# A change to a kernel

A Trainium2 kernel in Tile. Each change is traced through the code before it is run; then its result is given, and at the end why.

## The inputs

From the reference program:

~~~python
D_MODEL = 1024
BATCH = 1
SEQ = 1024
DEPTH = 1
DEC_BATCH = 8
DEC_SEQ = 16
PAST_LEN = 1024
CHUNK = 64
M_HEADS = 4
M_HEAD_DIM = 128
M_WIDTH = M_HEADS * M_HEAD_DIM
CONV_WIDTH = 4
A_HEADS = 8
A_HEAD_DIM = 64
A_WIDTH = A_HEADS * A_HEAD_DIM
BAND_CHUNKS = 8
WINDOW = BAND_CHUNKS * CHUNK
REL_CLIP = 128
N_REL = 2 * REL_CLIP + 1
EPS = 1e-6
IN_WIDTHS = (M_WIDTH, M_WIDTH, M_WIDTH, M_WIDTH, M_WIDTH, M_HEADS, M_HEADS,
             A_WIDTH, A_WIDTH, A_WIDTH, A_WIDTH, D_MODEL, D_MODEL)
D_IN = sum(IN_WIDTHS)
F_GATE_OFFSET = sum(IN_WIDTHS[:6])
kernel_name = "hybrid_mlstm_chunkband_stream_step"
_first_inputs = setup_inputs
_narrow_inputs = setup_inputs
~~~

The reference program's inputs, by name, type and shape:

~~~text
x_prompt: float32 [1, 1024, 1024]
x_sample: float32 [8, 16, 1024]
state_mlstm_C: float32 [1, 8, 4, 128, 128]
state_mlstm_n: float32 [1, 8, 4, 128]
state_mlstm_m: float32 [1, 8, 4]
state_mlstm_conv: float32 [1, 8, 3, 1024]
cache_attn_k: float32 [1, 8, 512, 8, 64]
cache_attn_v: float32 [1, 8, 512, 8, 64]
norm_g: float32 [1, 1024]
w_in: float32 [1, 1024, 6664]
b_in: float32 [1, 6664]
conv_w: float32 [1, 4, 1024]
conv_b: float32 [1, 1024]
m_head_g: float32 [1, 4, 128]
q_norm_g: float32 [1, 64]
k_norm_g: float32 [1, 64]
rel_bias: float32 [1, 8, 257]
w_bm: float32 [1, 512, 1024]
w_ba: float32 [1, 512, 1024]
w_out: float32 [1, 1024, 1024]
~~~

## The kernel

This version passes the check below. Parts that the changes do not touch are left out, as marked.

~~~python
from contextlib import ExitStack
import concourse.bass as bass
import concourse.tile as tile
from concourse import mybir
F32 = mybir.dt.float32
F32R = mybir.dt.float32r
I32 = mybir.dt.int32
AF = mybir.ActivationFunctionType
ALU = mybir.AluOpType
AX = mybir.AxisListType
PSUM = bass.MemoryType.PSUM
P = 128
NT = 9
NPT = 8
T = NT * P
TP = NPT * P
KD = 8
CH = 384
NCH = 3
NB = 8
TS = 16
EPS = 1e-6
BIG = 1e30
KSC = float(P ** -0.5)
HF = T // 2
HC = HF // 2
KH = KD // 2
def emit(tc, a, o, ctx):
    nc = tc.nc
    pe, dve, act, pool, sp = nc.tensor, nc.vector, nc.scalar, nc.gpsimd, nc.sync
    mm = pe.matmul
    def open_pool(name, bufs=1, side=None, space=None):
        es = ExitStack()
        kw = {"name": name, "bufs": bufs, "reuse_waits": "tile"}
        if side:
            kw["side"] = side
        if space is not None:
            kw["space"] = space
        return es, es.enter_context(tc.tile_pool(**kw))
    def keep(*args, **kw):
        es, p = open_pool(*args, **kw)
        ctx.enter_context(es)
        return p
    def rowb(ap, n):
        return bass.AP(tensor=ap.tensor, offset=ap.offset, ap=[[0, P], [1, n]])
    def f(ap):
        return ap.bitcast(F32)
    cp = keep("const", side="left")
    hp = keep("hT", side="left")
    dram = ctx.enter_context(tc.tile_pool(name="scratch", bufs=1, space=bass.MemoryType.DRAM))
    o_sc = dram.tile([4, P, T], F32, name="o_sc")
    g_sc = dram.tile([4, P, T], F32, name="g_sc")
    u_sc = dram.tile([8, P, T], F32, name="u_sc")
    qk_sc = dram.tile([8, P, T], F32, name="qk_sc")
# ... lines 55 to 57 left out
    tg_sc = dram.tile([16, P, T], F32, name="tg_sc")
    M_sc = dram.tile([36, P], F32, name="M_sc")
    dec_sc = dram.tile([64], F32, name="dec_sc")
    h_sc = dram.tile([2, P, KH, HF], F32, name="h_sc")
# ... lines 62 to 64 left out
    eps = cp.tile([P, 1], F32, name="eps")
    dve.memset(eps, EPS)
    ident = cp.tile([P, P], F32, name="ident")
    bn = cp.tile([P, 44], F32, name="bn")
    bh = cp.tile([P, 44], F32, name="bh")
    gqk = cp.tile([P, 2], F32, name="gqk")
    TOK = cp.tile([P, 4, 36], F32, name="TOK")
    DEC = cp.tile([P, 64], F32, name="DEC")
    G = cp.tile([P, 2, 36], F32, name="G")
    def consts():
        sp.dma_start(ident, a["ident"])
        sp.dma_start(bn, a["bn"])
        sp.dma_start(gqk, a["gqk"])
        dve.tensor_scalar(out=bh, in0=bn, scalar1=0.5, scalar2=None, op0=ALU.mult)
        dve.tensor_scalar(out=gqk[:, 0:1], in0=gqk[:, 0:1], scalar1=0.125, scalar2=None, op0=ALU.mult)
    def newton(y, v, t):
        dve.tensor_tensor(out=t, in0=y, in1=y, op=ALU.mult)
        dve.scalar_tensor_tensor(out=t, in0=t, scalar=-0.5, in1=v, op0=ALU.mult, op1=ALU.mult)
        dve.scalar_tensor_tensor(out=y, in0=t, scalar=1.5, in1=y, op0=ALU.add, op1=ALU.mult)
    def rsqrt(y, v, t):
        dve.tensor_scalar(out=y.bitcast(I32), in0=v.bitcast(I32), scalar1=-0.5, scalar2=1597463007.0, op0=ALU.mult, op1=ALU.add)
        for _ in range(3):
            newton(y, v, t)
    h1 = [hp.tile([P, KH, HF], F32R, name=f"h1_{q}") for q in ("hi", "lo")]
    h2 = [hp.tile([P, KH, T], F32R, name=f"h2_{q}") for q in ("hi", "lo")]
    def hcols(k, c0, c1):
        if not isinstance(k, slice) and k >= KH:
            return [t_[:, k - KH, c0:c1] for t_ in h2]
        if c1 <= HF:
            return [t_[:, k, c0:c1] for t_ in h1]
        assert c0 >= HF
        return [t_[:, k, c0 - HF:c1 - HF] for t_ in h21]
    def split(hi, lo, raw, eng=dve):
        act.activation(out=hi, in_=raw, func=AF.Copy)
        eng.tensor_tensor(out=lo, in0=raw, in1=f(hi), op=ALU.subtract)
    def mm3(ps, lhs, rhs, first, last):
        mm(ps, lhs[0], rhs[0], start=first, stop=False)
        mm(ps, lhs[0], rhs[1], start=False, stop=False)
        mm(ps, lhs[1], rhs[0], start=False, stop=last)
    def h_rhs(k, c):
        return hcols(k, c * HC, (c + 1) * HC)
    def hs(k, i):
# ... lines 107 to 117 stand in the diff
    gr = x0.tile([1, 1024], F32, tag="xt", name="gr", bufs=3)
    sp.dma_start(gr, a["norm_g"])
    gb = px0.tile([P, 1024], F32, name="gb", bufs=1)
    for _ in range(4):
# ... lines 122 to 127 stand in the diff
        if i == 0:
            consts()
        sq = x0.tile([P, 1024], F32, name="sq", bufs=1)
        st = x0.tile([P, 4], F32, name="st", bufs=3)
        ss, v, r, tt = (st[:, q:q + 1] for q in range(4))
        act.activation(out=sq, in_=xt, func=AF.Square, accum_out=ss)
        dve.tensor_scalar(out=v, in0=ss, scalar1=1.0 / 1024, scalar2=EPS, op0=ALU.mult, op1=ALU.add)
        act.activation(out=r, in_=v, func=AF.Ln)
        act.activation(out=r, in_=r, func=AF.Exp, scale=-0.5)
# ... lines 137 to 143 stand in the diff
            px = px0.tile([P, 512], F32, name="px", bufs=4)
# ... lines 145 to 151 stand in the diff
                split(mid[0], mid[1], px)
                for r_ in range(2):
                    pool.tensor_copy(out=h1[r_][:, :, c0:c0 + n1], in_=mid[r_][:, :, 0:n1])
# ... lines 155 to 197 stand in the diff
        if u == 0:
            dve.tensor_tensor(out=G[:, :, 4 * i:4 * i + 4], in0=ps[:, 256:264].rearrange("p (s h) -> p s h", s=2),
                              in1=bv[:, 256:264].rearrange("p (s h) -> p s h", s=2), op=ALU.add)
        elif u >= 2 and i >= 4:
            vd, r0 = (o["vp"], (i - 4) * P) if i < NPT else (o["vs"], 0)
            sp.dma_start(vd[r0:r0 + P, (u - 2) * 256:(u - 1) * 256], vt.rearrange("p h d -> p (h d)"))
    wts = None
    for i in range(NT):
        prenorm(i)
# ... lines 207 to 419 stand in the diff
        pe.transpose(pg[0:36, P:2 * P], G[:, 1, :], ident)
        IF = gscr(36, 2, P)
        dve.tensor_copy(out=IF.rearrange("p s t -> p (s t)"), in_=pg[0:36, 0:2 * P])
        I, Fg = IF[:, 0, :], IF[:, 1, :]
        rs = gscr(36, 2, P)
        sp.dma_start(rs, a["resets"])
        m0 = gscr(36, NB)
        sp.dma_start(m0[32:36, :], a["m0"])
        t1, bb, aa, A = gscr(36, P), gscr(36, P), gscr(36, P), gscr(36, P)
        ws, we, bd = gscr(36, P), gscr(36, P), gscr(36, P)
        act.activation(out=t1, in_=Fg, func=AF.Abs)
        act.activation(out=t1, in_=t1, func=AF.Exp, scale=-1.0)
        act.activation(out=t1, in_=t1, func=AF.Ln, bias=ones[0:36, 0:1])
        dve.scalar_tensor_tensor(out=t1, in0=Fg, scalar=0.0, in1=t1, op0=ALU.min, op1=ALU.subtract)
        dve.tensor_tensor_scan(out=bb, data0=rs[:, 0, :], data1=t1, initial=0.0, op0=ALU.mult, op1=ALU.add)
        dve.tensor_tensor(out=aa, in0=I, in1=bb, op=ALU.subtract)
        dve.tensor_tensor_scan(out=A, data0=rs[:, 1, :], data1=aa, initial=0.0, op0=ALU.add, op1=ALU.max)
        pg = pp.tile([P, 512], F32, tag="mK", name="pg")
        pe.transpose(pg[0:1, 0:36], bb[:, P - 1:P], ident[0:36, 0:36])
        pe.transpose(pg[0:1, 64:100], A[:, P - 1:P], ident[0:36, 0:36])
        ba = gscr(1, 2, 32)
        dve.tensor_copy(out=ba, in_=pg[0:1, 0:128].rearrange("p (s x) -> p s x", s=2)[:, :, 0:32])
        mr = gscr(1, 4, 32)
# ... lines 443 to 451 left out
        dve.tensor_tensor(out=mr[:, 3, :], in0=mr[:, 1, :], in1=mr[:, 2, :], op=ALU.subtract)
        act.activation(out=mr[:, 3, :], in_=mr[:, 3, :], func=AF.Exp)
# ... lines 454 to 456 left out
        ml = gscr(36, 2)
        dve.tensor_copy(out=ml[0:32, :], in_=pg[0:32, 128:130])
        sl = slice(32, 36)
        v3 = lambda t_: t_[sl, :].rearrange("p (b t) -> p b t", b=NB)
        msl = gscr(36, 3, NB)
# ... lines 462 to 464 left out
        dve.tensor_tensor(out=msl[sl, 2, :], in0=m0[sl, :], in1=msl[sl, 0, :], op=ALU.subtract)
        act.activation(out=msl[sl, 2, :], in_=msl[sl, 2, :], func=AF.Exp)
        sp.dma_start(dec_sc[32:64].rearrange("(h b) -> h b", h=4), msl[sl, 2, :])
        sp.dma_start(DEC, rowb(dec_sc, 64))
        pr = slice(0, 32)
# ... lines 470 to 472 left out
        dve.tensor_scalar(out=ws[pr, :], in0=A[pr, :], scalar1=ml[pr, 0:1], scalar2=-1.0, op0=ALU.subtract, op1=ALU.mult)
        dve.tensor_tensor(out=v3(ws), in0=m0b, in1=v3(A), op=ALU.subtract)
        dve.tensor_scalar(out=we[pr, :], in0=aa[pr, :], scalar1=ml[pr, 1:2], scalar2=None, op0=ALU.subtract)
        dve.tensor_tensor(out=v3(we), in0=v3(aa), in1=msl[sl, 0, :].unsqueeze(2).to_broadcast([4, NB, TS]), op=ALU.subtract)
        dve.tensor_tensor(out=bd, in0=bb, in1=A, op=ALU.add)
        act.activation(out=ws, in_=ws, func=AF.Exp)
        act.activation(out=we, in_=we, func=AF.Exp)
        act.activation(out=bd, in_=bd, func=AF.Exp, scale=-1.0)
        sp.dma_start(M_sc, A)
        pg = pp.tile([P, 512], F32, tag="mK", name="pg")
        for q, x in enumerate((aa, ws, we, bd)):
# ... lines 484 to 489 stand in the diff
    sp.dma_start(cb, a["conv_b"])
    mg = m1.tile([P, 4], F32, name="mg", bufs=1)
    sp.dma_start(mg, a["m_head_g"])
    for t_ in (cw, cb, mg):
        pool.tensor_scalar(out=t_, in0=t_, scalar1=0.5, scalar2=1.0, op0=ALU.mult, op1=ALU.mult)
    UW = 3 + TP + NB * (TS + 3)
    def conv_part(nt, out):
        u = m1.tile([P, UW], F32, tag="u", name="u", bufs=2)
        us = u[:, 3 + TP:].rearrange("p (b x) -> p b x", b=NB)
        pool.memset(u[:, 0:3], 0.0)
        sp.dma_start(us[:, :, 0:3], a["convst"][nt])
        sp.dma_start(u[:, 3:3 + TP], u_sc[nt][:, 0:TP])
        sp.dma_start(us[:, :, 3:], u_sc[nt][:, TP:T].rearrange("p (b t) -> p b t", b=NB))
# ... lines 503 to 505 left out
        for dst, tap in ((out[:, :TP], lambda j: u[:, j:j + TP]), (cs, lambda j: us[:, :, j:j + TS])):
            act.activation(out=dst, in_=tap(0), func=AF.Identity, scale=cw[:, nt, 0:1], bias=cb[:, nt:nt + 1])
            for j in range(1, 4):
                dve.scalar_tensor_tensor(out=dst, in0=tap(j), scalar=cw[:, nt, j:j + 1], in1=dst, op0=ALU.mult, op1=ALU.add)
        sg = m1.tile([P, T], F32, tag="sg", name="sg", bufs=1)
        act.activation(out=sg, in_=out, func=AF.Tanh)
        dve.scalar_tensor_tensor(out=out, in0=sg, scalar=1.0, in1=out, op0=ALU.add, op1=ALU.mult)
    def head_inputs(h):
        qT = m1.tile([P, T], F32, tag="qT", name="qT")
        kT = m1.tile([P, T], F32, tag="kT", name="kT")
# ... lines 516 to 522 stand in the diff
    sp.dma_start(cmask, a["cmask"])
    bsel = m2.tile([P, NB], F32, name="bsel", bufs=1)
    sp.dma_start(bsel, a["bsel"])
    QPm = m2.tile([P, 4, 48], F32, name="QPm", bufs=1)
    pool.memset(QPm, 0.0)
    def mlstm_head(h, qT, kT):
        Mb = m2.tile([P, NT, P], F32, tag="Mb", name="Mb", bufs=1)
        sp.dma_start(Mb, bass.AP(tensor=M_sc.tensor, offset=M_sc[h].offset, ap=[[0, P], [4 * P, NT], [1, P]]))
# ... lines 531 to 537 left out
        def state(g):
# ... lines 539 to 541 left out
            pk = pp.tile([P, 512], F32, tag="mK", name="mK")
            kw = m2.tile([P, 3, P], F32, tag="kw", name="kw")
            for c in range(3):
                i = 3 * g + c
                pe.transpose(pk[:, c * P:(c + 1) * P], kT[:, i * P:(i + 1) * P], ident)
            for c in range(3):
                act.activation(out=kw[:, c, :], in_=pk[:, c * P:(c + 1) * P], func=AF.Copy, scale=tk(2, 3 * g + c))
            pd = pp.tile([P, 512], F32, tag="mD", name="mD")
            n = min(3, NPT - 3 * g)
            for c in range(n):
                mm(pd[:, c * 129:(c + 1) * 129], kw[:, c, :], V1[:, c, :], start=True, stop=True)
            for c in range(n):
# ... lines 554 to 556 left out
                else:
                    dve.scalar_tensor_tensor(out=C[:, i, :], in0=C[:, i - 1, :], scalar=DEC[:, 4 * i + h:4 * i + h + 1],
                                             in1=pd[:, c * 129:(c + 1) * 129], op0=ALU.mult, op1=ALU.add)
# ... lines 560 to 573 left out
        def outs(g):
# ... lines 575 to 601 left out
            for c in range(3):
                i = 3 * g + c
                s = slice(c * 129, (c + 1) * 129)
                if i == 0:
                    act.activation(out=num[:, c, :], in_=pa[:, s], func=AF.Copy)
                else:
                    act.activation(out=num[:, c, :], in_=pb[:, s], func=AF.Copy, scale=tk(1, i))
            c0 = 1 if g == 0 else 0
            n_ = num[:, c0:, :].rearrange("p c v -> p (c v)")
            dve.tensor_tensor(out=n_, in0=pa[:, c0 * 129:387], in1=n_, op=ALU.add)
            sc = m2.tile([P, 24], F32, tag="sc", name="sc")
            den, inv, ss, v, y, t = (sc[:, 3 * q:3 * q + 3] for q in range(6))
            bd = TOK[:, 3, :].rearrange("p (i h) -> p i h", h=4)[:, 3 * g:3 * g + 3, h]
            dve.tensor_tensor(out=den, in0=num[:, :, 128], in1=bd, op=ALU.max)
            dve.scalar_tensor_tensor(out=den, in0=num[:, :, 128], scalar=-1.0, in1=den, op0=ALU.mult, op1=ALU.max)
            dve.reciprocal(out=inv, in_=den)
            hh = num[:, :, 0:128]
            dve.tensor_tensor(out=hh, in0=hh, in1=inv.unsqueeze(2).to_broadcast([P, 3, P]), op=ALU.mult)
            sq = m2.tile([P, 3, P], F32, tag="msq", name="msq", bufs=1)
            pool.tensor_tensor(out=sq, in0=hh, in1=hh, op=ALU.mult)
            dve.tensor_reduce(out=ss, in_=sq, op=ALU.add, axis=AX.X)
            dve.tensor_scalar(out=v, in0=ss, scalar1=1.0 / P, scalar2=EPS, op0=ALU.mult, op1=ALU.add)
            rsqrt(y, v, t)
            pool.tensor_tensor(out=hh, in0=hh, in1=y.unsqueeze(2).to_broadcast([P, 3, P]), op=ALU.mult)
            ph = pp.tile([P, 512], F32, tag="mH", name="mH")
            for c in range(3):
                pe.transpose(ph[:, c * P:(c + 1) * P], num[:, c, 0:128], ident)
            dve.scalar_tensor_tensor(out=gt, in0=ph[:, :CH], scalar=mg[:, h:h + 1], in1=gt, op0=ALU.mult, op1=ALU.mult)
# ... lines 630 to 636 left out
        sample_state(kw)
    for h in range(4):
        nxt = head_inputs(h + 1) if h < 3 else None
        mlstm_head(h, *prev)
        prev = nxt
        for _ in range(2):
            j = gates.pop(0)
            feature_tile(load_nt(a["wn"][20 + j], eng=pool), h_rhs, g_evac(j), n=HC)
    esPS.close()
    esM2.close()
    esM1.close()
    esB, bp_ = open_pool("attnP", bufs=2, side="right")
    esA, ap_ = open_pool("attn", bufs=2, side="right")
    esS, spl = open_pool("attnS", bufs=1, side="right")
    esPS, pp = open_pool("pA", bufs=1, space=PSUM)
    bm = spl.tile([P, P], F32, name="bm")
    sp.dma_start(bm, a["blockmask"])
    sel = spl.tile([P, 64], F32, name="sel")
    sp.dma_start(sel, a["sel"])
    def softmax(pS, nk, bias):
        pt = ap_.tile([P, 640], F32, tag="prob", name="prob")
        mx = ap_.tile([P, 4], F32, tag="mx", name="mx", bufs=4)
        view = pt[:, :nk]
        if len(pS.shape) == 3:
            view = view.rearrange("p (a b) -> p a b", a=pS.shape[1])
        dve.tensor_tensor_reduce(out=view, in0=pS, in1=bias, scale=1.0, scalar=-3e38, op0=ALU.add, op1=ALU.max,
                                 accum_out=mx[:, 0:1])
        dve.tensor_scalar(out=mx[:, 1:2], in0=mx[:, 0:1], scalar1=-1.0, scalar2=None, op0=ALU.mult)
        act.activation(out=pt[:, :nk], in_=pt[:, :nk], func=AF.Exp, bias=mx[:, 1:2], accum_out=mx[:, 2:3])
        dve.reciprocal(out=mx[:, 3:4], in_=mx[:, 2:3])
        pool.tensor_scalar(out=pt[:, :nk], in0=pt[:, :nk], scalar1=mx[:, 3:4], scalar2=1.0, op0=ALU.mult, op1=ALU.mult)
        return pt
    def transposed(pt, nb):
        pT = pp.tile([P, 1024], F32, tag="pT", name="pT")
# ... lines 671 to 675 left out
    def parts_of(src, half):
        raw = spl.tile([P, 512], F32, tag="raw", name="raw", bufs=3)
        for x in range(2):
            sp.dma_start(raw[64 * x:64 * x + 64, :], src[:, half * 512:half * 512 + 512])
        return raw
    def load_q(p, half):
        for j in range(2):
            raw = parts_of(qk_sc[p][64 * j:64 * j + 64], half)
            Qh[p, j, half] = bp_.tile([P, 512], F32R, tag=f"qh{j}{half}", name="q_hi", bufs=1)
            Ql[p, j, half] = bp_.tile([P, 512], F32R, tag=f"ql{j}{half}", name="q_lo", bufs=1)
            split(Qh[p, j, half], Ql[p, j, half], raw, pool)
    def load_kv(p):
        for half in range(2):
            for j in range(2):
                raw = parts_of(qk_sc[4 + p][64 * j:64 * j + 64], half)
                if not half:
                    Kst[p, j] = bp_.tile([P, TP], F32R, tag=f"K{j}", name="Kst", bufs=2)
                k_ = Kst[p, j][:, half * 512:half * 512 + 512]
# ... lines 694 to 697 left out
            vr = spl.tile([P, 512], F32, tag="raw", name="vraw", bufs=3)
# ... lines 699 to 705 left out
            BI[p, j] = bp_.tile([P, 640], F32, tag=f"bias{j}", name="bias", bufs=1)
# ... lines 707 to 733 left out
    def attend(p, i):
# ... lines 735 to 743 left out
        nk = nb * P
        probs = []
        for j in range(2):
# ... lines 747 to 749 left out
            parts = [(0, nk)] if nb < 5 else [(0, 320), (1, 320)]
# ... lines 751 to 766 left out
        for pr, t_ in probs:
# ... lines 768 to 770 left out
            src, st = transposed(pr, nb)
# ... lines 772 to 804 left out
    def sample(p):
# ... lines 806 to 816 left out
        for j in range(2):
# ... lines 818 to 822 left out
            for u in range(2):
                kr.append(spl.tile([P, 2, 512], F32, tag="kvr", name="kr", bufs=3))
# ... lines 825 to 835 left out
            for u in range(2):
                vr.append(spl.tile([P, 4, 4, 64], F32, tag="kvr", name="vr", bufs=3))
# ... lines 838 to 842 left out
            src, st = transposed(pr, 5)
# ... lines 844 to 866 left out
        px = pp.tile([P, 512], F32, tag="pv", name="px", bufs=2)
# ... lines 868 to 878 left out
    def chunk(c, w, rhs_of, evac, nk=KD):
        ps = pmain.tile([P, 512], F32, tag="pm", name="pm")
# ... lines 881 to 884 left out
    def tile_work():
        p = 0
        while p < 4 or gates:
            if p < 4 and (not p or all((p - 1, i) in done for i in range(6))):
                w = load_nt(a["wn"][16 + p], eng=pool)
                ev = silu_evac(16 + p, lambda c: za[:, c * HC:(c + 1) * HC])
# ... lines 891 to 909 left out
    def load_ops(src, k0):
        for c in range(4):
            for kk in range(0, 4, 2):
                s = slice(c * HC, (c + 1) * HC)
                raw = spl.tile([P, 1024], F32, tag="kvr", name="raw", bufs=3)[:, 0:2 * HC].rearrange("p (k t) -> p k t", k=2)
# ... lines 915 to 919 left out
    def um_evac(j):
        def ev(c, ps):
            s = slice(c * HC, (c + 1) * HC)
            t_ = stg.tile([P, HC], F32, tag="wqr", name="tm", bufs=4)
            sp.dma_start(t_, tg_sc[j][:, s])
            dve.scalar_tensor_tensor(out=t_, in0=t_, scalar=1.0, in1=ps, op0=ALU.add, op1=ALU.mult)
            act.dma_start(sm_sc[j][:, s], t_)
        return ev
    def run_line():
# ... lines 929 to 936 left out
        for _ in range(30):
            next(work["tiles"], None)
        line.now += 12000
        while True:
            while len(live) < 2 and queue:
                live.append(queue.pop(0))
            moved = False
            for th in live[:] + samples[:1]:
                n0 = line.now
                if next(th, "end") == "end":
                    if th in live:
                        live.remove(th)
# ... lines 949 to 958 left out
            if "tiles" in work:
                r = next(work["tiles"], "end")
# ... lines 961 to 966 left out
            if not did and not work and ums is not None:
                if next(ums, "end") == "end":
# ... lines 969 to 971 left out
                did = True
            if not did:
                if not live and not samples and not work and ums is None:
                    break
                line.now += 100
    run_line()
    load_ops(o_sc, 4)
    esPS.close()
# ... lines 980 to 985 stand in the diff
    x_lo = fp.tile([P, KD, T], F32R, name="x_lo", bufs=1)
    for j in range(8):
        sa = fp.tile([P, 2 * T], F32, tag="sa", name="sa")
        sm, ta = sa[:, 0:T], sa[:, T:2 * T]
        sp.dma_start(sm, sm_sc[j])
        sp.dma_start(ta, tg_sc[8 + j])
        def ev_a(c, ps):
            s = slice(c * CH, (c + 1) * CH)
            dve.scalar_tensor_tensor(out=ta[:, s], in0=ta[:, s], scalar=1.0, in1=ps, op0=ALU.add, op1=ALU.mult)
            pool.tensor_tensor(out=sm[:, s], in0=sm[:, s], in1=ta[:, s], op=ALU.add)
            split(x_hi[:, j, s], x_lo[:, j, s], sm[:, s])
        feature_tile(load_nt(a["wba"][j], 4), lambda k, c: hcols(4 + k, c * CH, (c + 1) * CH), ev_a, 4, pp, "pu")
    def x_rhs(k, c):
        s = slice(c * CH, (c + 1) * CH)
        return x_hi[:, k, s], x_lo[:, k, s]
    for e in range(8):
        def ev(c, ps):
            xr = stg.tile([P, CH], F32, tag="wqr", name="xr", bufs=4).rearrange("p (i t) -> p i t", i=3)
            sp.dma_start(xr, a["xT"][3 * c:3 * c + 3, :, e, :].rearrange("i p t -> p i t"))
            dve.scalar_tensor_tensor(out=xr, in0=ps.rearrange("p (i t) -> p i t", i=3), scalar=0.5, in1=xr, op0=ALU.mult, op1=ALU.add)
            act.dma_start(o["y"][e][:, c * CH:(c + 1) * CH], xr.rearrange("p i t -> p (i t)"))
        feature_tile(load_nt(a["wout"][e]), x_rhs, ev, KD, pp, "pu")
    esPS.close()
    esF.close()
def layout(x):
# ... lines 1011 to 1015 left out
    d["xT"] = c(xa.reshape(NT, P, KD, P).transpose(0, 3, 2, 1))
    w = x["w_in"][0].reshape(KD, P, 6664).transpose(1, 0, 2)
# ... lines 1018 to 1024 left out
    def cols(*rng):
        return c(np.concatenate([w[:, :, s:s + n] for s, n in rng], 2)), np.concatenate([b[s:s + n] for s, n in rng])
    vs = [cols((off["mv"], 256), (off["mi"], 8)), cols((off["mv"] + 256, 256)), cols((off["av"], 256)), cols((off["av"] + 256, 256))]
# ... lines 1028 to 1042 left out
    d["gqk"] = c(np.stack([np.tile(x[n][0], 2) for n in ("q_norm_g", "k_norm_g")], 1))
# ... lines 1044 to 1066 left out
    first = np.where(np.arange(36)[:, None] < 32, t[None, :] == 0, t[None, :] % TS == 0)
# ... lines 1068 to 1100 left out
~~~

## The check

Each version is built for the chip and then run in the instruction-level simulator with its race detector on. The run must end, and the outputs must be finite and agree with the reference within bounds. A version can fail by a data race, a semaphore race, a deadlock, NaN or inf, wrong values, a read of memory that it has not written, or a refusal by the build. The simulator fills memory that was never written with NaN and refuses most reads of bytes that still belong to an earlier tile. Tile gives a tile its slot at its first write; tiles of one tag take their slots in the order in which the code first writes them, while other ready work may be reordered; a deadlock over slots is found when the kernel is built. The race detector takes semaphore waits and drains, with what follows from them, as order. Queue order serves between TensorE's matmuls and transposes, except in the row-tile case below; on another engine it does not order a compute instruction's write after an earlier compute instruction's read, whatever the distance. It also counts as data races, when nothing orders them, two engines on one PSUM bank and 32-partition quadrant, reads included; two matmuls from different row tiles of one tiling mode into one bank and quadrant; and two Pool instructions in which different Q7 cores both read or both write the same 16 partitions, the cores being counted from each operand's start partition. A wait on an engine's compute instruction covers its earlier compute instructions. Most reads of SBUF or PSUM bytes last written under another tensor's name are refused, padding included.

## Change 1, to the kernel above

~~~diff
--- before.py
+++ after.py
@@ -107,11 +107,12 @@
         if k < KH and i == 4:
             return [t_[:, k, :] for t_ in mid]
         return hcols(k, i * P, (i + 1) * P)
+    wp = keep("wts", side="left")
+    esH, hq = open_pool("h21a", side="left")
+    h21 = [hq.tile([P, KH, HF], F32R, name=f"h21_{q}") for q in ("hi", "lo")]
     esS, sp_ = open_pool("sums", side="right")
-    S_hi = [sp_.tile([P, KH, HF], F32R, name=f"S{r}_hi") for r in range(1, 5)]
-    S_lo = [sp_.tile([P, KH, HF], F32R, name=f"S{r}_lo") for r in range(1, 5)]
-    esH, hq = open_pool("h21a", side="right")
-    h21 = [hq.tile([P, KH, HF], F32R, name=f"h21_{q}") for q in ("hi", "lo")]
+    S = {r: [sp_.tile([P, KH, HF], F32R, name=f"S{r}_{q}") for q in ("hi", "lo")] for r in range(1, 4)}
+    pmain = keep("pmain", bufs=2, space=PSUM)
     es0, x0 = open_pool("x0", bufs=2, side="right")
     esp0, px0 = open_pool("px0", bufs=2, space=PSUM)
     mid = [x0.tile([P, KH, P], F32R, name=f"mid{q}", bufs=1) for q in range(2)]
@@ -122,6 +123,13 @@
         mm(gb[:, 0:P], ones, ones, start=True, stop=True)
     for q in range(2):
         mm(gb[:, q * 512:(q + 1) * 512], ones[0:1, :], gr[:, q * 512:(q + 1) * 512], start=True, stop=True)
+    def w_raw():
+        return wp.tile([P, 528], F32, tag="wr", name="wr", bufs=7)
+    def w_halves(raw, n, eng=dve):
+        hi = wp.tile([P, 528], F32R, tag="wh", name="wh", bufs=8)
+        lo = wp.tile([P, 528], F32R, tag="wl", name="wl", bufs=8)
+        split(hi[:, :n], lo[:, :n], raw[:, :n], eng)
+        return hi, lo
     def prenorm(i):
         xt = x0.tile([P, 1024], F32, tag="xt", name="xt", bufs=3)
         sp.dma_start(xt, a["x"][i])
@@ -137,7 +145,6 @@
         newton(r, v, tt)
         c0, c1 = i * P, (i + 1) * P
         n1 = max(0, min(HF, c1) - c0)
-        pxs = []
         for q in range(2):
             x = slice(q * 512, (q + 1) * 512)
             dve.scalar_tensor_tensor(out=xt[:, x], in0=xt[:, x], scalar=r, in1=gb[:, x], op0=ALU.mult, op1=ALU.mult)
@@ -145,7 +152,6 @@
             for k in range(4):
                 pe.transpose(px[:, k * P:(k + 1) * P], xt[:, (4 * q + k) * P:(4 * q + k + 1) * P], ident)
             px = px.rearrange("p (k t) -> p k t", k=4)
-            pxs.append(px)
             if q:
                 split(h2[0][:, :, c0:c1], h2[1][:, :, c0:c1], px)
             elif 0 < n1 < P:
@@ -155,43 +161,23 @@
                     pool.tensor_copy(out=h21[r_][:, :, 0:P - n1], in_=mid[r_][:, :, n1:P])
             else:
                 split(*hcols(slice(0, KH), c0, c1), px)
-        if n1 < P:
-            n, s = P - n1, slice(c0 + n1 - HF, c1 - HF)
-            x21, x22 = (px[:, :, n1:P] for px in pxs)
-            s1, s2 = (x0.tile([P, KH, P], F32, tag="sx", name="sx", bufs=5)[:, :, 0:n] for _ in range(2))
-            act.activation(out=s1, in_=x22, func=AF.Copy)
-            dve.tensor_tensor(out=s1, in0=x21, in1=s1, op=ALU.add)
-            x11, x12 = (x0.tile([P, KH, P], F32, tag="sx", name="sx", bufs=5)[:, :, 0:n] for _ in range(2))
-            pool.tensor_tensor(out=x11, in0=f(h1[0][:, :, s]), in1=f(h1[1][:, :, s]), op=ALU.add)
-            pool.tensor_tensor(out=x12, in0=f(h2[0][:, :, s]), in1=f(h2[1][:, :, s]), op=ALU.add)
-            pool.tensor_tensor(out=s2, in0=s1, in1=x11, op=ALU.subtract)
-            split(S_hi[0][:, :, s], S_lo[0][:, :, s], s1, pool)
-            split(S_hi[1][:, :, s], S_lo[1][:, :, s], s2, pool)
-            s3 = x0.tile([P, KH, P], F32, tag="sx", name="sx", bufs=5)[:, :, 0:n]
-            dve.tensor_tensor(out=s3, in0=x11, in1=x21, op=ALU.subtract)
-            split(S_hi[2][:, :, s], S_lo[2][:, :, s], s3, pool)
-            pool.tensor_tensor(out=s2, in0=x12, in1=s2, op=ALU.subtract)
-            split(S_hi[3][:, :, s], S_lo[3][:, :, s], s2)
-    esM, pmain0 = open_pool("pmain0", bufs=2, space=PSUM)
     def value_weights(u, eng):
         n = 264 if u == 0 else 256
         w = []
-        for k in range(KD):
-            wr = x0.tile([P, 264], F32, tag="wr", name="wr", bufs=3)
-            sp.dma_start(wr[:, :n], a[f"wv{u}"][:, k, :])
-            wh = x0.tile([P, 264], F32R, tag="wh", name="wh", bufs=11)
-            wl = x0.tile([P, 264], F32R, tag="wl", name="wl", bufs=11)
-            split(wh[:, :n], wl[:, :n], wr[:, :n], eng)
-            w.append((wh[:, :n], wl[:, :n]))
-        bv = x0.tile([P, 264], F32, tag="bv", name="bv", bufs=1)
+        for k in range(0, KD, 2):
+            wr = w_raw()
+            sp.dma_start(wr[:, :2 * n].rearrange("p (k c) -> p k c", k=2), a[f"wv{u}"][:, k:k + 2, :])
+            hi, lo = w_halves(wr, 2 * n, eng)
+            w += [(hi[:, x * n:(x + 1) * n], lo[:, x * n:(x + 1) * n]) for x in range(2)]
+        bv = hq.tile([P, 264], F32, tag="bv", name="bv", bufs=1)
         sp.dma_start(bv[:, :n], rowb(a["bv"][u], n))
         return n, w, bv
     def values(u, i, wts):
         n, w, bv = wts
-        ps = pmain0.tile([P, 512], F32, tag="pm", name="pm")
+        ps = pmain.tile([P, 512], F32, tag="pm", name="pm")
         for k in range(KD):
             mm3(ps[:, :n], hs(k, i), w[k], k == 0, k == KD - 1)
-        vt = x0.tile([P, 2, P], F32, tag="vt", name="vt")
+        vt = hq.tile([P, 2, P], F32, tag="vt", name="vt", bufs=2)
         dve.tensor_tensor(out=vt.rearrange("p h d -> p (h d)"), in0=ps[:, 0:256], in1=bv[:, 0:256], op=ALU.add)
         for j in range(2):
             sp.dma_start(v_sc[2 * u + j][:, i, :], vt[:, j, :])
@@ -207,213 +193,40 @@
         if i == 0:
             wts = value_weights(0, pool)
         values(0, i, wts)
-    for u in range(1, 4):
-        wts = value_weights(u, dve)
-        for i in range(NT):
-            values(u, i, wts)
-    for q in range(2):
-        sp.dma_start(h_sc[q], f(h21[q]))
-    esM.close()
     esp0.close()
     es0.close()
-    esH.close()
-    esW, wp = open_pool("pairw", side="right")
-    esPS, pp = open_pool("pP", bufs=2, space=PSUM)
-    onesb = cp.tile([P, P], F32R, name="onesb")
-    class Ring:
-        slots = [wp.tile([P, HC], F32, tag=f"ring{k}", name="ring", bufs=1) for k in range(20)]
+    esS4, s4 = open_pool("sum4", side="right")
+    S[4] = [s4.tile([P, KH, HF], F32R, name=f"S4_{q}") for q in ("hi", "lo")]
+    esX, sx = open_pool("sumx", side="right")
+    esG, pp = open_pool("pG", space=PSUM)
+    gs_ = sx.tile([36, 1700], F32, name="gscr")
+    class Scratch:
         n = 0
-    def buf():
-        Ring.n += 1
-        return Ring.slots[(Ring.n - 1) % len(Ring.slots)]
-    ob = Ring.slots[-1][:, 0:P]
-    sp.dma_start(ob, a["onesb"])
-    act.activation(out=onesb, in_=ob, func=AF.Copy)
-    def quarter(half, kh, s):
-        c = slice(s * HC, (s + 1) * HC) if not kh else slice(half * HF + s * HC, half * HF + (s + 1) * HC)
-        return [t_[:, :, c] for t_ in (h2 if kh else h1)]
-    def sums(r, s):
-        c = slice(s * HC, (s + 1) * HC)
-        return S_hi[r - 1][:, :, c], S_lo[r - 1][:, :, c]
-    def pair_weights(n1, n2):
-        def load(n, q):
-            t_ = wp.tile([P, KH, P], F32, tag="wr", name="wr", bufs=7)
-            sp.dma_start(t_, a["wn"][n][:, KH * q:KH * q + KH, :])
-            return t_
-        def halves(x):
-            hi = wp.tile([P, KH, P], F32R, tag="wh", name="wh", bufs=8)
-            lo = wp.tile([P, KH, P], F32R, tag="wl", name="wl", bufs=8)
-            split(hi, lo, x)
-            return hi, lo
-        def sub(out, x, y):
-            pool.tensor_tensor(out=out, in0=x, in1=y, op=ALU.subtract)
-        b11, b12, b22, b21 = load(n1, 0), load(n2, 0), load(n2, 1), load(n1, 1)
-        w = {1: halves(b11)}
-        sub(b11, b12, b11)
-        w[5] = halves(b11)
-        t2 = wp.tile([P, KH, P], F32, tag="t2", name="t2", bufs=1)
-        sub(t2, b22, b11)
-        w[6] = halves(t2)
-        w[2] = halves(b21)
-        w[3] = halves(b22)
-        sub(b12, b22, b12)
-        w[7] = halves(b12)
-        sub(b21, b21, t2)
-        w[4] = halves(b21)
-        return w
-    def product(ps, w, x, first):
-        for k in range(KH):
-            for l, r in ((0, 0), (0, 1), (1, 0)):
-                mm(ps, w[l][:, k, :], x[r][:, k, :], start=first and k + l + r == 0, stop=k == KH - 1 and l == 1, skip_group_check=True)
-    def add(eng, out, x, y):
-        eng.tensor_tensor(out=out, in0=x, in1=y, op=ALU.add)
-    def chunk_of(w, s, ev):
-        X, W, Z = (pp.tile([P, 512], F32, tag=t_, name=t_)[:, :HC] for t_ in ("pX", "pW", "pZ"))
-        p1, p5, u2, t_ = buf(), buf(), buf(), buf()
-        product(X, w[1], quarter(0, 0, s), True)
-        act.activation(out=p1, in_=X, func=AF.Copy)
-        product(W, w[5], sums(1, s), True)
-        act.activation(out=p5, in_=W, func=AF.Copy)
-        pool.tensor_tensor(out=t_, in0=p1, in1=p5, op=ALU.add)
-        product(Z, w[6], sums(2, s), True)
-        add(dve, u2, Z, p1)
-        yield
-        product(X, w[2], quarter(0, 1, s), False)
-        ev(0, 0, s, X, False)
-        product(W, w[3], sums(4, s), False)
-        add(dve, u2, W, u2)
-        ev(1, 0, s, u2, True)
-        product(Z, w[7], sums(3, s), False)
-        add(dve, t_, Z, t_)
-        ev(1, 1, s, t_, True)
-        yield
-        product(Z, w[4], quarter(1, 1, s), False)
-        add(dve, p1, Z, p1)
-        ev(0, 1, s, p1, True)
-        yield
-    def cols(half, s):
-        return slice(half * HF + s * HC, half * HF + (s + 1) * HC)
-    def ev_plain(n1, n2):
-        def ev(e, half, s, x, own):
-            n = (n1, n2)[e]
-            t_ = x if own else buf()
-            act.activation(out=t_, in_=x, func=AF.Identity, bias=bn[:, n:n + 1])
-            sp.dma_start(u_sc[n][:, cols(half, s)], t_)
-        return ev
-    def ev_norm(p):
-        def ev(e, half, s, x, own):
-            n = 36 + 4 * e + p
-            z, y, t_ = (x if own else buf()), buf(), buf()
-            c, b = (wp.tile([P, HC], F32R, tag=f"sq{q}", name="sq", bufs=2) for q in range(2))
-            act.activation(out=z, in_=x, func=AF.Identity, bias=bn[:, n:n + 1])
-            act.activation(out=y, in_=z, func=AF.Square)
-            split(c, b, y, pool)
-            pn = pp.tile([P, 512], F32, tag="pN", name="pN")[:, :HC]
-            mm(pn, onesb, c, start=True, stop=False)
-            mm(pn, onesb, b, start=False, stop=True)
-            act.activation(out=y, in_=pn, func=AF.Ln, scale=1.0 / 64, bias=eps)
-            act.activation(out=y, in_=y, func=AF.Exp, scale=-0.5)
-            dve.scalar_tensor_tensor(out=t_, in0=y, scalar=-0.5 / 64, in1=y, op0=ALU.mult, op1=ALU.mult)
-            dve.scalar_tensor_tensor(out=t_, in0=pn, scalar=64 * EPS, in1=t_, op0=ALU.add, op1=ALU.mult)
-            dve.scalar_tensor_tensor(out=y, in0=t_, scalar=1.5, in1=y, op0=ALU.add, op1=ALU.mult)
-            dve.scalar_tensor_tensor(out=z, in0=z, scalar=gqk[:, e:e + 1], in1=y, op0=ALU.mult, op1=ALU.mult)
-            c_ = cols(half, s)
-            sp.dma_start(qk_sc[4 * e + p][:, c_], z)
-            if e and c_.stop > 512:
-                lo = max(c_.start, 512)
-                sp.dma_start(o["kT"][p][:, lo - 512:c_.stop - 512], z[:, lo - c_.start:])
-        return ev
-    def half_z(dst, x, n):
-        t_ = buf()
-        act.activation(out=dst, in_=x, func=AF.Identity, scale=0.5, bias=bh[:, n:n + 1])
-        act.activation(out=t_, in_=dst, func=AF.Tanh)
-        dve.scalar_tensor_tensor(out=dst, in0=t_, scalar=1.0, in1=dst, op0=ALU.add, op1=ALU.mult)
-    def ev_gate(h):
-        held = {}
-        def ev(e, half, s, x, own):
-            t_ = x if own else buf()
-            if e == 0:
-                act.activation(out=t_, in_=x, func=AF.Tanh, scale=0.5, bias=bh[:, 8 + h:9 + h])
-            else:
-                half_z(t_, x, 12 + h)
-            held[e, half, s] = t_
-            if (1 - e, half, s) in held:
-                to, tz = held[0, half, s], held[1, half, s]
-                dve.scalar_tensor_tensor(out=tz, in0=to, scalar=1.0, in1=tz, op0=ALU.add, op1=ALU.mult)
-                sp.dma_start(g_sc[h][:, cols(half, s)], tz)
-        return ev
-    jobs = [(36 + p, 40 + p, ev_norm(p)) for p in range(4)]
-    jobs += [(h, 4 + h, ev_plain(h, 4 + h)) for h in range(4)]
-    jobs += [(8 + h, 12 + h, ev_gate(h)) for h in range(4)]
-    last = None
-    for n1, n2, ev in jobs:
-        w = pair_weights(n1, n2)
-        for s in range(2):
-            ch = chunk_of(w, s, ev)
-            next(ch)
-            if last:
-                next(last)
-            next(ch)
-            last = ch
-    next(last)
-    esPS.close()
-    esW.close()
-    esS.close()
-    hq = keep("h21b", side="left")
-    h21 = [hq.tile([P, KH, HF], F32R, name=f"h21_{q}") for q in ("hi", "lo")]
-    for q in range(2):
-        sp.dma_start(f(h21[q]), h_sc[q])
-    wp = keep("ntw", side="left")
-    stg = keep("stage", bufs=2, side="left")
-    pmain = keep("pmain", bufs=2, space=PSUM)
-    def load_nt(src, nk=KD, eng=dve):
-        parts = []
-        for q in range(nk // 4):
-            wr = wp.tile([P, 4, P], F32, tag="wr", bufs=2, name="wr")
-            sp.dma_start(wr, src[:, 4 * q:4 * q + 4, :])
-            wh = wp.tile([P, 4, P], F32R, tag="wh", bufs=3, name="wh")
-            wl = wp.tile([P, 4, P], F32R, tag="wl", bufs=3, name="wl")
-            split(wh, wl, wr, eng)
-            parts.append((wh, wl))
-        return [(parts[k // 4][0][:, k % 4, :], parts[k // 4][1][:, k % 4, :]) for k in range(nk)]
-    def feature_chunk(c, w, rhs_of, evac, nk=KD, ppool=None, tag="pm", n=CH):
-        ps = (ppool or pmain).tile([P, 512], F32, tag=tag, name="pm")
-        for k in range(nk):
-            mm3(ps[:, :n], w[k], rhs_of(k, c), k == 0, k == nk - 1)
-        evac(c, ps[:, :n])
-    def feature_tile(w, rhs_of, evac, nk=KD, ppool=None, tag="pm", n=CH):
-        for c in range(T // n):
-            feature_chunk(c, w, rhs_of, evac, nk, ppool, tag, n)
-    def g_evac(j):
-        def ev(c, ps):
-            t_ = stg.tile([P, HC], F32, tag="th", name="tg")
-            act.activation(out=t_, in_=ps, func=AF.Tanh, scale=0.5, bias=bh[:, 20 + j:21 + j])
-            sp.dma_start(tg_sc[j][:, c * HC:(c + 1) * HC], t_)
-        return ev
-    def silu_evac(n, dst_of):
-        def ev(c, ps):
-            dst = dst_of(c)
-            t_ = stg.tile([P, HC], F32, tag="th", name="th")
-            act.activation(out=dst, in_=ps, func=AF.Identity, scale=0.5, bias=bh[:, n:n + 1])
-            act.activation(out=t_, in_=dst, func=AF.Tanh)
-            dve.scalar_tensor_tensor(out=dst, in0=t_, scalar=1.0, in1=dst, op0=ALU.add, op1=ALU.mult)
-        return ev
-    gates = list(range(16))
-    esPS, pp = open_pool("pM", bufs=1, space=PSUM)
-    esM1, m1 = open_pool("mlstm1", bufs=2, side="right")
-    class Scratch:
-        parts = []
     def gscr(*shape):
         n = 1
         for x in shape[1:]:
             n *= x
-        if not Scratch.parts or Scratch.parts[-1][1] + n > T:
-            tag = ("sg", "go")[len(Scratch.parts)]
-            Scratch.parts.append([m1.tile([P, T], F32, tag=tag, name="gscr", bufs=1), 0])
-        t_, k = Scratch.parts[-1]
-        Scratch.parts[-1][1] += n
-        v = t_[0:shape[0], k:k + n]
+        v = gs_[0:shape[0], Scratch.n:Scratch.n + n]
+        Scratch.n += n
         return v if len(shape) == 2 else v.rearrange("p (a b) -> p a b", a=shape[1])
+    NS = 6
+    SB = HF // NS
+    def quarter_sums(b):
+        s = slice(b * SB, (b + 1) * SB)
+        s2 = slice(HF + b * SB, HF + (b + 1) * SB)
+        t = [sx.tile([P, KH, SB], F32, tag=f"sx{q}", name="sx", bufs=1) for q in range(4)]
+        src = ((dve, h21, s), (dve, h2, s2), (pool, h1, s), (pool, h2, s))
+        for x, (eng, q, c) in zip(t, src):
+            eng.tensor_tensor(out=x, in0=f(q[0][:, :, c]), in1=f(q[1][:, :, c]), op=ALU.add)
+        x21, x22, x11, x12 = t
+        dve.tensor_tensor(out=x22, in0=x21, in1=x22, op=ALU.add)
+        split(S[1][0][:, :, s], S[1][1][:, :, s], x22)
+        dve.tensor_tensor(out=x21, in0=x11, in1=x21, op=ALU.subtract)
+        split(S[3][0][:, :, s], S[3][1][:, :, s], x21)
+        pool.tensor_tensor(out=x11, in0=x22, in1=x11, op=ALU.subtract)
+        split(S[2][0][:, :, s], S[2][1][:, :, s], x11, pool)
+        pool.tensor_tensor(out=x12, in0=x12, in1=x11, op=ALU.subtract)
+        split(S[4][0][:, :, s], S[4][1][:, :, s], x12, pool)
     def gate_rows():
         pg = pp.tile([P, 512], F32, tag="mK", name="pg")
         pe.transpose(pg[0:36, 0:P], G[:, 0, :], ident)
@@ -484,6 +297,196 @@
             pe.transpose(pg[:, q * 36:(q + 1) * 36], x, ident[0:36, 0:36])
         dve.tensor_copy(out=TOK.rearrange("p q x -> p (q x)"), in_=pg[:, 0:144])
         dve.tensor_scalar(out=TOK[:, 2, :], in0=TOK[:, 2, :], scalar1=KSC, scalar2=None, op0=ALU.mult)
+    for u in range(1, 4):
+        wts = value_weights(u, dve)
+        for i in range(NT):
+            values(u, i, wts)
+            if u == 1 and i == 2:
+                gate_rows()
+            if (i == 4 or i == 8) and u < 4:
+                quarter_sums(2 * u - 2 + (i == 8))
+    for q in range(2):
+        sp.dma_start(h_sc[q], f(h21[q]))
+    esG.close()
+    esX.close()
+    esH.close()
+    esR, rp = open_pool("ring", side="left")
+    esPS, pp = open_pool("pP", bufs=2, space=PSUM)
+    onesb = cp.tile([P, P], F32R, name="onesb")
+    class Ring:
+        slots = [rp.tile([P, HC], F32, tag=f"ring{k}", name="ring", bufs=1) for k in range(22)]
+        n = 0
+    def buf():
+        Ring.n += 1
+        return Ring.slots[(Ring.n - 1) % len(Ring.slots)]
+    ob = Ring.slots[-1][:, 0:P]
+    sp.dma_start(ob, a["onesb"])
+    act.activation(out=onesb, in_=ob, func=AF.Copy)
+    def quarter(half, kh, s):
+        c = slice(s * HC, (s + 1) * HC) if not kh else slice(half * HF + s * HC, half * HF + (s + 1) * HC)
+        return [t_[:, :, c] for t_ in (h2 if kh else h1)]
+    def sums(r, s):
+        c = slice(s * HC, (s + 1) * HC)
+        return [t_[:, :, c] for t_ in S[r]]
+    def pair_weights(n1, n2):
+        def load(n, q):
+            t_ = w_raw()
+            sp.dma_start(t_[:, 0:512], a["wn"][n][:, KH * q:KH * q + KH, :].rearrange("p k c -> p (k c)"))
+            return t_
+        def halves(x):
+            return [t_[:, 0:512].rearrange("p (k c) -> p k c", k=KH) for t_ in w_halves(x, 512)]
+        def sub(out, x, y):
+            pool.tensor_tensor(out=out[:, 0:512], in0=x[:, 0:512], in1=y[:, 0:512], op=ALU.subtract)
+        b11, b12, b22, b21 = load(n1, 0), load(n2, 0), load(n2, 1), load(n1, 1)
+        w = {1: halves(b11)}
+        sub(b11, b12, b11)
+        w[5] = halves(b11)
+        t2 = w_raw()
+        sub(t2, b22, b11)
+        w[6] = halves(t2)
+        w[2] = halves(b21)
+        w[3] = halves(b22)
+        sub(b12, b22, b12)
+        w[7] = halves(b12)
+        sub(b21, b21, t2)
+        w[4] = halves(b21)
+        return w
+    def product(ps, w, x, first):
+        for k in range(KH):
+            for l, r in ((0, 0), (0, 1), (1, 0)):
+                mm(ps, w[l][:, k, :], x[r][:, k, :], start=first and k + l + r == 0, stop=k == KH - 1 and l == 1, skip_group_check=True)
+    def add(eng, out, x, y):
+        eng.tensor_tensor(out=out, in0=x, in1=y, op=ALU.add)
+    def chunk_of(w, s, ev):
+        X, W, Z = (pp.tile([P, 512], F32, tag=t_, name=t_)[:, :HC] for t_ in ("pX", "pW", "pZ"))
+        p1, p5, u2, t_ = buf(), buf(), buf(), buf()
+        product(X, w[1], quarter(0, 0, s), True)
+        act.activation(out=p1, in_=X, func=AF.Copy)
+        product(W, w[5], sums(1, s), True)
+        act.activation(out=p5, in_=W, func=AF.Copy)
+        pool.tensor_tensor(out=t_, in0=p1, in1=p5, op=ALU.add)
+        product(Z, w[6], sums(2, s), True)
+        add(dve, u2, Z, p1)
+        yield
+        product(X, w[2], quarter(0, 1, s), False)
+        ev(0, 0, s, X, False)
+        product(W, w[3], sums(4, s), False)
+        add(dve, u2, W, u2)
+        ev(1, 0, s, u2, True)
+        product(Z, w[7], sums(3, s), False)
+        add(dve, t_, Z, t_)
+        ev(1, 1, s, t_, True)
+        yield
+        product(Z, w[4], quarter(1, 1, s), False)
+        add(dve, p1, Z, p1)
+        ev(0, 1, s, p1, True)
+        yield
+    def cols(half, s):
+        return slice(half * HF + s * HC, half * HF + (s + 1) * HC)
+    def ev_plain(n1, n2):
+        def ev(e, half, s, x, own):
+            n = (n1, n2)[e]
+            t_ = x if own else buf()
+            act.activation(out=t_, in_=x, func=AF.Identity, bias=bn[:, n:n + 1])
+            sp.dma_start(u_sc[n][:, cols(half, s)], t_)
+        return ev
+    def ev_norm(p):
+        def ev(e, half, s, x, own):
+            n = 36 + 4 * e + p
+            z, y = (x if own else buf()), buf()
+            c, b = (rp.tile([P, HC], F32R, tag=f"sq{q}", name="sq", bufs=3) for q in range(2))
+            act.activation(out=z, in_=x, func=AF.Identity, bias=bn[:, n:n + 1])
+            act.activation(out=y, in_=z, func=AF.Square)
+            split(c, b, y, pool)
+            pn = pmain.tile([P, 512], F32, tag="pm", name="pn")[:, :HC]
+            mm(pn, onesb, c, start=True, stop=False)
+            mm(pn, onesb, b, start=False, stop=True)
+            act.activation(out=y, in_=pn, func=AF.Ln, scale=1.0 / 64, bias=eps)
+            act.activation(out=y, in_=y, func=AF.Exp, scale=-0.5)
+            dve.scalar_tensor_tensor(out=pn, in0=pn, scalar=64 * EPS, in1=y, op0=ALU.add, op1=ALU.mult)
+            dve.scalar_tensor_tensor(out=pn, in0=pn, scalar=-0.5 / 64, in1=y, op0=ALU.mult, op1=ALU.mult)
+            dve.scalar_tensor_tensor(out=y, in0=pn, scalar=1.5, in1=y, op0=ALU.add, op1=ALU.mult)
+            dve.scalar_tensor_tensor(out=z, in0=z, scalar=gqk[:, e:e + 1], in1=y, op0=ALU.mult, op1=ALU.mult)
+            c_ = cols(half, s)
+            sp.dma_start(qk_sc[4 * e + p][:, c_], z)
+            if e and c_.stop > 512:
+                lo = max(c_.start, 512)
+                sp.dma_start(o["kT"][p][:, lo - 512:c_.stop - 512], z[:, lo - c_.start:])
+        return ev
+    def half_z(dst, x, n):
+        t_ = buf()
+        act.activation(out=dst, in_=x, func=AF.Identity, scale=0.5, bias=bh[:, n:n + 1])
+        act.activation(out=t_, in_=dst, func=AF.Tanh)
+        dve.scalar_tensor_tensor(out=dst, in0=t_, scalar=1.0, in1=dst, op0=ALU.add, op1=ALU.mult)
+    def ev_gate(h):
+        held = {}
+        def ev(e, half, s, x, own):
+            t_ = x if own else buf()
+            if e == 0:
+                act.activation(out=t_, in_=x, func=AF.Tanh, scale=0.5, bias=bh[:, 8 + h:9 + h])
+            else:
+                half_z(t_, x, 12 + h)
+            held[e, half, s] = t_
+            if (1 - e, half, s) in held:
+                to, tz = held[0, half, s], held[1, half, s]
+                dve.scalar_tensor_tensor(out=tz, in0=to, scalar=1.0, in1=tz, op0=ALU.add, op1=ALU.mult)
+                sp.dma_start(g_sc[h][:, cols(half, s)], tz)
+        return ev
+    jobs = [(h, 4 + h, ev_plain(h, 4 + h)) for h in range(4)]
+    jobs += [(36 + p, 40 + p, ev_norm(p)) for p in range(4)]
+    jobs += [(8 + h, 12 + h, ev_gate(h)) for h in range(4)]
+    last = None
+    for n1, n2, ev in jobs:
+        w = pair_weights(n1, n2)
+        for s in range(2):
+            ch = chunk_of(w, s, ev)
+            next(ch)
+            if last:
+                next(last)
+            next(ch)
+            last = ch
+    next(last)
+    esPS.close()
+    esR.close()
+    esS4.close()
+    esS.close()
+    esH, hq = open_pool("h21b", side="right")
+    h21 = [hq.tile([P, KH, HF], F32R, name=f"h21_{q}") for q in ("hi", "lo")]
+    for q in range(2):
+        sp.dma_start(f(h21[q]), h_sc[q])
+    stg = keep("stage", bufs=2, side="left")
+    def load_nt(src, nk=KD, eng=dve):
+        parts = []
+        for q in range(nk // 4):
+            wr = w_raw()
+            sp.dma_start(wr[:, 0:512], src[:, 4 * q:4 * q + 4, :].rearrange("p k c -> p (k c)"))
+            parts.append([t_[:, 0:512].rearrange("p (k c) -> p k c", k=4) for t_ in w_halves(wr, 512, eng)])
+        return [(parts[k // 4][0][:, k % 4, :], parts[k // 4][1][:, k % 4, :]) for k in range(nk)]
+    def feature_chunk(c, w, rhs_of, evac, nk=KD, ppool=None, tag="pm", n=CH):
+        ps = (ppool or pmain).tile([P, 512], F32, tag=tag, name="pm")
+        for k in range(nk):
+            mm3(ps[:, :n], w[k], rhs_of(k, c), k == 0, k == nk - 1)
+        evac(c, ps[:, :n])
+    def feature_tile(w, rhs_of, evac, nk=KD, ppool=None, tag="pm", n=CH):
+        for c in range(T // n):
+            feature_chunk(c, w, rhs_of, evac, nk, ppool, tag, n)
+    def g_evac(j):
+        def ev(c, ps):
+            t_ = stg.tile([P, HC], F32, tag="th", name="tg")
+            act.activation(out=t_, in_=ps, func=AF.Tanh, scale=0.5, bias=bh[:, 20 + j:21 + j])
+            sp.dma_start(tg_sc[j][:, c * HC:(c + 1) * HC], t_)
+        return ev
+    def silu_evac(n, dst_of):
+        def ev(c, ps):
+            dst = dst_of(c)
+            t_ = stg.tile([P, HC], F32, tag="th", name="th")
+            act.activation(out=dst, in_=ps, func=AF.Identity, scale=0.5, bias=bh[:, n:n + 1])
+            act.activation(out=t_, in_=dst, func=AF.Tanh)
+            dve.scalar_tensor_tensor(out=dst, in0=t_, scalar=1.0, in1=dst, op0=ALU.add, op1=ALU.mult)
+        return ev
+    gates = list(range(16))
+    esPS, pp = open_pool("pM", bufs=1, space=PSUM)
+    esM1, m1 = open_pool("mlstm1", bufs=2, side="right")
     cw = m1.tile([P, 8, 4], F32, name="cw", bufs=1)
     sp.dma_start(cw, a["conv_w"])
     cb = m1.tile([P, 8], F32, name="cb", bufs=1)
@@ -516,7 +519,6 @@
         conv_part(h, qT)
         conv_part(4 + h, kT)
         return qT, kT
-    gate_rows()
     prev = head_inputs(0)
     esM2, m2 = open_pool("mlstm2", bufs=2, side="right")
     cmask = m2.tile([P, 2, P], F32, name="cmask", bufs=1)
@@ -980,6 +982,7 @@
     esS.close()
     esA.close()
     esB.close()
+    esH.close()
     esF, fp = open_pool("fin", bufs=2, side="right")
     esPS, pp = open_pool("pF", bufs=6, space=PSUM)
     x_hi = fp.tile([P, KD, T], F32R, name="x_hi", bufs=1)
~~~

### Trace

1. The diff, in order.
   - Pools: `wp` is now kept on the left. `h21a` moves to the left. `S` holds r = 1..3 in `sums`. `pmain` is kept from the start.
   - `w_raw`/`w_halves` add tags wr (7), wh (8) and wl (8), each [P, 528].
   - `prenorm` loses its sums and the `sx` tag.
   - `value_weights` loads two k per DMA. `bv` and `vt` go to `hq`.
   - After `x0` closes come `sum4` (S[4]), `sumx` (gscr, sx0..sx3) and PSUM pool `pG`. `quarter_sums` is new.
   - `gate_rows` is called inside the u loop at u=1, i=2.
   - The ring is in `rp`, 22 slots, with sq bufs 3. `pn` comes from `pmain`, and the Newton step runs in place in PSUM. The job order changes.
   - `h21b` goes to the right and closes before `fin`. `load_nt` uses the shared weight tags.

2. PSUM banks.
   - Start: pm 2, gb 2 (4096 B), px 4, total 8.
   - Values phase: pm 2 and mK 1.
   - Pair phase: pX, pW, pZ at 2 each plus pm 2, total 8; `pN` is gone.
   - Fin: pu 6 plus pm 2, total 8.
   All printed sums fit.

3. Pool nesting.
   - Left: const, hT, wts, h21a; h21a closes, then ring opens and closes, then stage.
   - Right: sums, x0; x0 closes; sum4, sumx; sumx closes; sum4 and sums close; then h21b with the mlstm and attention pools above it, and `esH.close()` follows `esB.close()`.
   - The name `esS` is rebound only after the first was closed.
   Each side is last in, first out.

4. Do the sums still match? The old s1 = x21+x22, s2 = s1-x11, s3 = x11-x21, s4 = x12-s2. In the new code `x22` becomes s1; `x21` becomes x11-x21 = s3; `x11` becomes s1-x11 = s2; `x12` becomes x12-s2 = s4. They are split into S[1], S[3], S[2], S[4] respectively. s3 reads x11 before x11 is overwritten, and Tile tracks that as a write after a read. The values match.

5. Coverage. SB = 576/6 = 96. At u=1: i=4 gives b=0, i=8 gives b=1. u=2 gives 2 and 3; u=3 gives 4 and 5. The slices run 0:96 to 480:576, and 576:672 to 1056:1152 of h2. All of h1, h21 and h2 was written by the nine prenorms. The S tiles are complete before `sums` reads them.

6. Moved `gate_rows`. It reads G, filled by `values(0, i)` for i = 0..8, all before u=1. `pp` is pG at the call. Printed gscr widths: 256+256+8+512+384+64+128+2+24 = 1634, against 1700. Lines 443 to 451, 454 to 456, 462 to 464 and 470 to 472 are left out; a further 66 words would fit. `[:, :, 0:32]` of pg reads columns 0:32 and 64:96, both written by the transposes. `ones` is not printed at its creation, but the old code read it here after `x0` had closed, so its life spans the new place.

7. Weights. For u=0, 2n = 528, exactly the tile. The view `hi[:, x*n:(x+1)*n]` covers k and k+1. For u≥1, 512 columns are written and only 512 read. In `pair_weights`, `t2` is a fifth wr tile of 7. A job makes 7 wh tiles out of 8 slots; the next job is prepared while the last stage of the previous one still needs only `w[4]`, and 7+1 = 8. Slots wanted by the new job come from w1, w5, w6, w2, w3 and w7, whose products are already emitted. No cycle follows.

8. `ev_norm`. pn = (pn + 64·EPS)·y, then pn·(-0.5/64)·y, then (pn+1.5)·y: the same Newton step. Each instruction has one PSUM tensor input, pn, and y in SBUF; the output is fp32. The Trainium skill's PSUM page allows VectorE 4-byte writes and at most one PSUM tensor input, so the operands are legal. GpSimd does not touch pn. The ScalarE read of pn (Ln) precedes the DVE write through y, which that DVE instruction reads.

9. SBUF space. The Trainium skill's SBUF page gives 224 KiB less 16 KiB of descriptor scratch, so about 208 KiB per partition.
   - hT: h1 is 2·4·576·4 = 18,432; h2 is 36,864. Together 55,296.
   - wts: 528·4 = 2,112 per tile; (7+8+8)·2,112 = 48,576.
   - h21a: 18,432 + bv 1,056 + vt 2·1,024 = 21,536.
   - sums: 6·9,216 = 55,296.
   - These four: 180,704.

10. While x0 is open: xt 3·4,096 = 12,288, sq 4,096, mid 4,096, st about 96, total 20,576. Sum 201,280. Const: ident 512, bn 176, bh 176, TOK 576, DEC 256, G 288, onesb 512, plus small tiles and `ones`; about 3,100 with padding. Total about 204,400. This phase fits.

11. After x0: sum4 is 2·9,216 = 18,432. sumx is gscr 1,700·4 = 6,800 and sx 4·(4·96·4) = 6,144, total 12,944. Sum: 180,704 + 18,432 + 12,944 = 212,080. Only about 750 B are left for const, yet ident and TOK alone are 1,088. The printed large const tiles without onesb make 1,984, giving 214,064; with onesb 214,576, and near 215,180 if `ones` is 512 B and padding counts. The excess is 1,072 B at the very least.

12. Could these pools not be live together? `h21a` closes after `esX.close()`, and quarter_sums reads h21 while writing sx tiles, S[1..3] and S[4]. `values` uses wts, bv and vt in the same loop. All are open at once. [36, 1700] does not help either: fewer partitions still reserve the bytes on all 128. The overlap stands.

13. Is the limit consistent with other phases? Pair phase: 55,296 + 48,576 + 55,296 + 18,432 + ring 22·1,152 = 25,344 + sq 6·1,152 = 6,912, total 209,856; with about 3,100 of const it is about 212,960, just inside 212,992. The old first phase: 55,296 + S 73,728 + h21 18,432 + x0 about 60,320 = 207,776 plus const, about 210,900, also inside. Nothing passing exceeds 212,992.

14. Fin: 55,296 + 48,576 + x 73,728 + sa 18,432 = 196,032, plus stage and const, about 207,600. It fits because `esH` is closed. `hcols(4 + k, ...)` reads only h2 there, so closing h21b is safe. The mlstm and attention totals cannot be formed from the printed lines.

15. Weighing. Dataflow, banks, slots and operand rules close in steps 2 to 8. The one fault is the space of the values phase, where sum4 and sumx are opened over sums, wts and h21a: at least 214,064 B against about 208 KiB. It is met at build time, on every schedule. The remaining doubt is whether the allocator's exact limit is the stated 208 KiB. The forecast is a refusal for lack of SBUF space.

Verdict before the run: the build refuses it (chance of passing: 23 in 100).

### Result

The version was refused by the build.

~~~text
ValueError: Not enough space for pool "sumx" with 12.65625 kb per partition, max_allocated=0 in MemoryType.SB. There was 10.34375 kb per partition left
  Pool allocated at kernel.py:39
  line 1101, in kernel: build(nc, arrays)
  line 1093, in build: with ExitStack() as ctx:
~~~

## Trying a fix

Step 11 found it: padded, gscr 6,816 plus sx 6,144 are the message's 12.65625 kb; 10.34375 kb remain, 2,368 B short. Those lives can follow each other. The same figure leaves the pair phase's 209,856 B (step 13) 128 B over, so one ring slot goes too.

~~~diff
--- before.py
+++ after.py
@@ -198,5 +198,5 @@
     esS4, s4 = open_pool("sum4", side="right")
     S[4] = [s4.tile([P, KH, HF], F32R, name=f"S4_{q}") for q in ("hi", "lo")]
-    esX, sx = open_pool("sumx", side="right")
+    esX, sx = open_pool("gscr", side="right")
     esG, pp = open_pool("pG", space=PSUM)
     gs_ = sx.tile([36, 1700], F32, name="gscr")
@@ -304,4 +304,6 @@
             if u == 1 and i == 2:
                 gate_rows()
+                esX.close()
+                esX, sx = open_pool("sumx", side="right")
             if (i == 4 or i == 8) and u < 4:
                 quarter_sums(2 * u - 2 + (i == 8))
@@ -315,5 +317,5 @@
     onesb = cp.tile([P, P], F32R, name="onesb")
     class Ring:
-        slots = [rp.tile([P, HC], F32, tag=f"ring{k}", name="ring", bufs=1) for k in range(22)]
+        slots = [rp.tile([P, HC], F32, tag=f"ring{k}", name="ring", bufs=1) for k in range(21)]
         n = 0
     def buf():
~~~

The values phase now needs 6,816 B, then 6,144 B, of 10,592 B. The pair phase needs 208,704 B against 209,728 B beside const. The longest ring life, p1 in ev_norm, spans about 13 buf() calls, so 21 slots keep every value. The main risk is later: the kept wts pool takes 32,192 B more than the old ntw under the mlstm and attention pools, whose totals rest on left-out lines. Chance of passing: 66 in 100.

The patched version was refused by the build.

~~~text
ValueError: Not enough space for pool "attnS" with 24.75 kb per partition, max_allocated=0 in MemoryType.SB. There was 1.5 kb per partition left
  Pool allocated at kernel.py:39
  line 1103, in kernel: build(nc, arrays)
  line 1095, in build: with ExitStack() as ctx:
~~~

### A second try, on top of the first

The first fault is gone: sumx and the ring are no longer refused, and a later one that they hid now shows. attnS needs 24.75 kb, 25,344 B; 1.5 kb, 1,536 B, are left, so 23,808 B are missing. The change keeps wts to the end, at (7+8+8)·2,112 = 48,576 B, while load_nt's old ntw pool took (2+3+3)·2,048 = 16,384 B. The excess, 32,192 B, is larger than the gap; h21b only moved sides. The repair is to give those bytes back once the pair phase is over. Closing wts after esR, in left-side order, and reopening wp with 512 columns and the old counts does so, and w_raw and w_halves still serve load_nt. Shrinking wts throughout would starve pair_weights, which holds seven wh tiles.

~~~diff
--- before.py
+++ after.py
@@ -108,5 +108,6 @@
             return [t_[:, k, :] for t_ in mid]
         return hcols(k, i * P, (i + 1) * P)
-    wp = keep("wts", side="left")
+    esW, wp = open_pool("wts", side="left")
+    wdim = (528, 7, 8)
     esH, hq = open_pool("h21a", side="left")
     h21 = [hq.tile([P, KH, HF], F32R, name=f"h21_{q}") for q in ("hi", "lo")]
@@ -125,8 +126,8 @@
         mm(gb[:, q * 512:(q + 1) * 512], ones[0:1, :], gr[:, q * 512:(q + 1) * 512], start=True, stop=True)
     def w_raw():
-        return wp.tile([P, 528], F32, tag="wr", name="wr", bufs=7)
+        return wp.tile([P, wdim[0]], F32, tag="wr", name="wr", bufs=wdim[1])
     def w_halves(raw, n, eng=dve):
-        hi = wp.tile([P, 528], F32R, tag="wh", name="wh", bufs=8)
-        lo = wp.tile([P, 528], F32R, tag="wl", name="wl", bufs=8)
+        hi = wp.tile([P, wdim[0]], F32R, tag="wh", name="wh", bufs=wdim[2])
+        lo = wp.tile([P, wdim[0]], F32R, tag="wl", name="wl", bufs=wdim[2])
         split(hi[:, :n], lo[:, :n], raw[:, :n], eng)
         return hi, lo
@@ -451,4 +452,7 @@
     esPS.close()
     esR.close()
+    esW.close()
+    wp = keep("ntw", side="left")
+    wdim = (512, 2, 3)
     esS4.close()
     esS.close()
~~~

attnS then finds 1,536 + 32,192 = 33,728 B for its 25,344 B. The mlstm, attention and fin phases return to the totals of the passing kernel or less, and load_nt has the slot counts that passed there. Every load_nt call follows the reopening. What remains is risk that no build has reached yet: a race or a slot wait in the moved gate_rows, in quarter_sums or in the new weight tags, and left-out uses of wp. Chance of passing: 80 in 100.

The patched version passed the check.

The run confirms that the patched version builds and passes the simulator's check; it was not run on a chip. The patch cures the fault. It gives up the overlap of gscr with the `sx` tiles, and the large weight tags after the pair phase. No run tested the 21-slot ring alone. The second cause's "sumx and the ring are no longer refused" is loose about the ring: the first message named only `sumx`.

## Why change 1 failed

The rule comes from the messages: a pool must fit in the bytes left per partition beside every pool that is live with it, and cutting the partitions to 36 saves nothing. Before the change, gscr used the `sg` and `go` tags of `mlstm1` after the sums were closed, so it needed no room beside them. The quarter sums used the `sx` tiles of `x0`, which did stand beside all four sums, but that phase fitted: it had no `wts` pool and no gscr (step 13).

The second fault follows the same rule in another phase. A pool kept to the end of the kernel is paid for in every later phase, at the size of its largest use. The old `ntw` pool held only what `load_nt` needs, which protected the attention pools. One pool sized for `value_weights` and `pair_weights` took that room away.

The repair separates lifetimes in both places. gscr closes before the `sx` tiles open, and `wts` closes before the smaller pool opens. In each case the later pool takes over bytes whose earlier use has ended.

On a chip. The build refuses this version, so no program exists and nothing reaches a chip.

The trace in hindsight. Step 11 decided the first refusal, with step 12 showing that the pools are live together: at least 214,064 B against about 208 KiB. The first message puts the total 2,368 B over.

Step 13 is false where it takes the pair phase, "just inside 212,992", to fit. Beside const, the first message leaves 199,136 + 10,592 = 209,728 B, and the pair phase needs 209,856 B, 128 B over. The 21 slots of the patched version give 208,704 B beside const. The overflow with 22 slots was never run, since the first build stopped earlier and both tries had 21.

Step 15 is false where it calls the values phase "the one fault". Step 14 had left the attention total open, and the second message settles it: the phase was 23,808 B over. The two wts sizes, 48,576 and 16,384 B, could be compared from printed lines alone, and their difference of 32,192 B was reason enough to doubt that phase. With it given back, 8,384 B stay free beside `attnS`.

The first result settles step 15's doubt in favour of a refusal; the remaining bytes agree with a limit of about 208 KiB. Step 6 leaned on left-out lines for spare gscr words, and const on unprinted tiles.

To carry over. When a change moves pools so that more are live at once, or keeps one open longer, add up every phase in bytes per partition, with const and padding. Treat a phase that comes within a few hundred bytes of the limit as undecided. Where a total cannot be formed, compare the phase before and after the change: the difference often can be.
